# A change to a kernel

A Trainium2 kernel in raw Bass. Each change is traced through the code before it is run; then its result is given, and at the end why.

## The inputs

From the reference program:

~~~python
D_MODEL = 1024
BATCH = 1
SEQ = 1024
DEPTH = 2
DEC_BATCH = 8
DEC_SEQ = 16
PAST_LEN = 128
CHUNK = 64
N_MIXERS = 2
N_A = (DEPTH + 1) // 2
N_B = DEPTH // 2
H_A = 4
DK = D_MODEL // (2 * H_A)
DV = D_MODEL // H_A
QK_W = H_A * DK
V_W = H_A * DV
A_PROJ = 2 * QK_W + 2 * V_W + 2 * H_A
GATE_CAP = 15.0
F_BIAS = 3.0
MLP_CHUNK = 128
G_B = 4
MLP_INNER = 2 * D_MODEL
DG = MLP_INNER // G_B
D_FF = -(-8 * D_MODEL // (3 * 256)) * 256
EPS = 1e-6
kernel_name = 'hybrid_mlstm_chunkmlp_stream_step'
_drawn_inputs = setup_inputs
def setup_inputs(seed: int = 0) -> dict:
    key = jax.random.key(seed)
    ks = jax.random.split(key, 24)
    f32 = jnp.float32
    nrm = lambda k, s, sc: jax.random.normal(k, s, f32) * sc
    a_b_gate = jnp.concatenate([
        nrm(ks[8], (N_A, H_A), 0.1),
        F_BIAS + nrm(ks[9], (N_A, H_A), 0.5)], axis=-1)
    return {
        'x_prompt': nrm(ks[0], (BATCH, SEQ, D_MODEL), 1.0),
        'x_sample': nrm(ks[1], (DEC_BATCH, DEC_SEQ, D_MODEL), 1.0),
        'state_C': nrm(ks[2], (DEC_BATCH, N_A, H_A, DV, DK), 0.1),
        'state_n': nrm(ks[3], (DEC_BATCH, N_A, H_A, DK), 0.5),
        'state_m': nrm(ks[4], (DEC_BATCH, N_A, H_A), 0.5),
        'g_mix': 1.0 + nrm(ks[5], (DEPTH, D_MODEL), 0.02),
        'g_ffn': 1.0 + nrm(ks[6], (DEPTH, D_MODEL), 0.02),
        'g_final': 1.0 + nrm(ks[7], (D_MODEL,), 0.02),
        'a_w_in': nrm(ks[10], (N_A, D_MODEL, A_PROJ), D_MODEL ** -0.5),
        'a_b_gate': a_b_gate,
        'a_g_out': 1.0 + nrm(ks[11], (N_A, V_W), 0.02),
        'a_w_out': nrm(ks[12], (N_A, V_W, D_MODEL), V_W ** -0.5),
        'b_w_in': nrm(ks[13], (N_B, D_MODEL, 2 * MLP_INNER), D_MODEL ** -0.5),
        'b_g_v': 1.0 + nrm(ks[14], (N_B, MLP_INNER), 0.02),
        'b_w_s': nrm(ks[15], (N_B, G_B, MLP_CHUNK, MLP_CHUNK), MLP_CHUNK ** -0.5),
        'b_b_s': 1.0 + nrm(ks[16], (N_B, G_B, MLP_CHUNK), 0.02),
        'b_w_out': nrm(ks[17], (N_B, MLP_INNER, D_MODEL), MLP_INNER ** -0.5),
        'f_w_gu': nrm(ks[18], (DEPTH, D_MODEL, 2 * D_FF), D_MODEL ** -0.5),
        'f_w_down': nrm(ks[19], (DEPTH, D_FF, D_MODEL), D_FF ** -0.5),
    }
def setup_inputs(seed=0):
    import zlib
    import numpy as np
    out = dict(_drawn_inputs(seed))
    spreads = {}
    factors = {'g_ffn': 2.974, 'g_final': 2.865, 'a_g_out': 4.658, 'b_g_v': 2.786, 'b_b_s': 5.418}
    for name, (base, spread) in spreads.items():
        noise = np.random.default_rng([zlib.crc32(name.encode()), seed]).standard_normal(out[name].shape)
        drawn = base * np.exp(spread * noise) if base else spread * noise
        out[name] = __import__('jax').numpy.asarray(drawn.astype(out[name].dtype))
    for name, factor in factors.items():
        out[name] = (out[name] * factor).astype(out[name].dtype)
    return out
~~~

## The kernel

This version passes the check below. Parts that the changes do not touch are left out, as marked.

~~~python
from contextlib import ExitStack
import concourse.bass as bass
import concourse.mybir as mybir
from concourse.alu_op_type import AluOpType as ALU
ACT = mybir.ActivationFunctionType
F32 = mybir.dt.float32
F32R = mybir.dt.float32r
AX_X = mybir.AxisListType.X
P = 128
D = 1024
KD = D // P
SEQ = 1024
DEC_B, DEC_S = 8, 16
NT = (SEQ + DEC_B * DEC_S) // P
NP = SEQ // P
TOK = NT * P
NG = 3
TG = TOK // NG
TPG = NT // NG
H, DK, DV = 4, 128, 256
QK_W, V_W = H * DK, H * DV
A_PROJ = 2 * QK_W + 2 * V_W + 2 * H
CAP = 15.0
INNER = 2 * D
NF = INNER // P
G_B = 4
FPG = NF // G_B
# ... lines 28 to 31 left out
G_OUT, G_MIX, G_FFN, G_FINAL, G_V, G_ALL = 0, KD, 3 * KD, 5 * KD, 6 * KD, 6 * KD + NF
Q_A, Q_M, Q_WI, Q_EMT, Q_WS, Q_DECAY, NQ = 0, 1, 2, 3, 4, 5, 6
class WeightPhase:
# ... lines 35 to 39 left out
    def count(self, i, u, add=0):
        return i * self.n + (self.base + u + add)
    def raw(self, u):
        return (self.base + u) % 2
    def loads(self, i, u):
        return i * (self.n // 2) + ((self.base + u) // 2 + 1)
N_FFN = D_FF // (2 * P)
W_GATES = WeightPhase(None, 1, [0], [5])
W_HEADS = WeightPhase(W_GATES, H, [2, 1, 0, 2, 0, 2, 1, 0], [3, 3, 3, 3, 2, 2, 5, 3])
W_FFN0 = WeightPhase(W_HEADS, N_FFN, [2, 1, 0, 2, 1, 0], [3] * 6)
W_BV = WeightPhase(W_FFN0, NF // 4, [2, 1, 0, 1], [3, 2, 3, 2])
W_BU = WeightPhase(W_BV, NF // 4, [2, 1, 0, 1], [3, 2, 3, 2])
# ... lines 52 to 57 stand in the diff
def ticket(name, k=0):
    return [t for t, x in enumerate(TICKETS) if x == name][k]
def taken(t):
    mine = TICKETS[t] in BY_ACT
    return sum((x in BY_ACT) == mine for x in TICKETS[:t + 1])
NTICK = len(TICKETS)
N_ACT = sum(x in BY_ACT for x in TICKETS)
N_DVE = NTICK - N_ACT
def build(nc, x_prompt, x_sample, state_C, state_n, state_m, g_mix, g_ffn, g_final,
          a_w_in, a_b_gate, a_g_out, a_w_out, b_w_in, b_g_v, b_w_s, b_b_s, b_w_out,
          f_w_gu, f_w_down,
          y_prompt, y_sample, C_prompt, n_prompt, m_prompt, C_sample, n_sample, m_sample, v_rows):
    ctx = ExitStack()
    with ctx:
        def sb(name, shape, dt=F32, stack=ctx):
            return stack.enter_context(nc.sbuf_tensor(name, shape, dt))
        def sem(name):
            return ctx.enter_context(nc.semaphore(name))
# ... lines 76 to 79 left out
        ident = sb("ident", [P, P])
# ... lines 81 to 86 left out
        with ExitStack() as part:
            xn_hi = sb("xn_hi", [P, KD, TOK], F32R, part)
            xn_lo = sb("xn_lo", [P, KD, TOK], F32R, part)
        with ExitStack() as part:
            x_in = sb("x_in", [P, NT, D], F32, part)
            gain_rows = sb("gain_rows", [G_ALL, P], F32, part)
        with ExitStack() as part:
# ... lines 94 to 150 left out
        with ExitStack() as part:
# ... lines 152 to 155 left out
            sq_f = sb("sq_f", [P, KD, TG], F32, part)
            ssum_f = sb("ssum_f", [P, 2, TOK], F32, part)
            rstd_f = sb("rstd_f", [P, TOK], F32, part)
        with ExitStack() as part:
            vs = sb("vs", [P, NT, NF, P], F32, part)
        with ExitStack() as part:
            p_lo = sb("p_lo", [P, NT, NF, P], F32R, part)
# ... lines 163 to 168 stand in the diff
                w_s_smp = sb("w_s_smp", [P, G_B, P], F32, sub)
# ... lines 170 to 179 stand in the diff
        row_buf = [w_s_in[:, :, :].rearrange("p g s -> p (g s)"), t_b[:, :, :].rearrange("p a t -> p (a t)")[:, 0:RQ]]
        ps = [ctx.enter_context(nc.psum_tensor(f"ps{b}", [P, 512], F32)) for b in range(8)]
        def bank(b, n=TG):
            return ps[b % 8][:, 0:n]
        const_ok = sem("const_ok")
        x_loaded = [sem(f"x_loaded{g}") for g in range(NG)]
        rows_loaded = sem("rows_loaded")
# ... lines 187 to 190 left out
        hi_split, split, used = sem("hi_split"), sem("units_split"), sem("units_used")
# ... lines 192 to 195 left out
        dve_step = sem("dve_step")
# ... lines 197 to 212 left out
        s_scaled = [sem(f"s_scaled{x}") for x in range(2)]
        g_silu = [sem(f"g_silu{x}") for x in range(2)]
        h_full = [sem(f"h_full{x}") for x in range(2)]
        h_his = [sem(f"h_his{x}") for x in range(2)]
        h_los = [sem(f"h_los{x}") for x in range(2)]
        d_mm = [sem(f"d_mm{x}") for x in range(2)]
        d_add = [sem(f"d_add{x}") for x in range(2)]
        bv_scaled, bu_scaled = sem("bv_scaled"), sem("bu_scaled")
# ... lines 221 to 227 stand in the diff
        bu_mm, bu_gelu, bu_gate, bu_bias = sem("bu_mm"), sem("bu_gelu"), sem("bu_gate"), sem("bu_bias")
        ps_hi, ps_lo = sem("ps_hi"), sem("ps_lo")
        bo_mm, bo_add = sem("bo_mm"), sem("bo_add")
        yt_pe, yt_act, yt_dve = sem("yt_pe"), sem("yt_act"), sem("yt_dve")
        block = ctx.enter_context(nc.Block())
        def tok(t, g):
            return t[..., g * TG:(g + 1) * TG]
# ... lines 235 to 237 left out
        def _(sp):
            for g in range(NG):
                for c in range(TPG * g, TPG * g + TPG):
                    src = x_prompt[0, c * P:(c + 1) * P, :] if c < NP else x_sample.rearrange("b s d -> (b s) d")
                    sp.dma_start(x_in[:, c, :], src).then_inc(x_loaded[g], 16)
                if g == 0:
                    for at, src, n in ((G_MIX, g_mix.rearrange("l (k p) -> (l k) p", p=P), 2 * KD),
# ... lines 245 to 247 left out
                                       (G_V, b_g_v.rearrange("l (k p) -> (l k) p", p=P), NF)):
                        sp.dma_start(gain_rows[at:at + n, :], src).then_inc(rows_loaded, 16)
            def load(phase, i, u, src, width=P):
                if phase is not W_GATES:
                    sp.wait_ge(split, phase.count(i, u, -1))
                r = phase.raw(u)
                dst = w_raw[r][:, :, 0:width]
                if len(src.shape) == 2:
                    dst = w_raw[r][:, :, :].rearrange("p k n -> p (k n)")
                sp.dma_start(dst, src).then_inc(raw_loaded[r], 16)
            a_in = a_w_in[0].rearrange("(k p) n -> p k n", p=P)
            sp.wait_ge(raw_clear, 1)
            load(W_GATES, 0, 0, a_in[:, :, A_PROJ - 2 * H:A_PROJ], 2 * H)
            sp.dma_start(m_in[:, :], state_m[:, 0, :].unsqueeze(1).to_broadcast([DEC_B, DEC_S, H]))\
                .then_inc(small_loaded, 16)
            sp.dma_start(g_bias[:, :], a_b_gate.rearrange("l (g o) -> (l g) o", o=1)).then_inc(small_loaded, 16)
# ... lines 264 to 268 left out
            sp.wait_ge(gate_dve, 6)
            sp.dma_start(m_prompt[0], m_out[0:1, 0, :]).then_inc(stored, 16)
            sp.dma_start(m_sample[:, 0, :], m_out[0:P:DEC_S, 1, :]).then_inc(stored, 16)
            with sp.Fori(0, H) as h:
                for u, col in enumerate((h * DK, h * DK + QK_W)):
                    load(W_HEADS, h, u, a_in[:, :, bass.ds(col, P)])
                sp.wait_ge(c_stored, h * (16 * 5) + 1)
                for j in range(2):
                    sp.dma_start(c_nat[:, j, :, :], c_in[bass.ds(h, 1), j].rearrange("o v b d -> (o v) b d"))\
                        .then_inc(c_loaded, 16)
                sp.dma_start(n_nat[:, :], n_in[bass.ds(h, 1)].rearrange("o b d -> (o b) d")).then_inc(n_loaded, 16)
                for u in range(2, 6):
                    at = 2 * QK_W + (u % 2) * P + (V_W if u >= 4 else 0)
                    load(W_HEADS, h, u, a_in[:, :, bass.ds(h * DV + at, P)])
                for u in range(6, 8):
                    load(W_HEADS, h, u, a_out[bass.ds(h * 2 + (u - 6), 1)].rearrange("o p n -> (o p) n"))
                sp.wait_ge(t_act, h * N_ACT + taken(ticket("cfin")))
                sp.dma_start(C_prompt[0, 0].rearrange("h (j v) d -> h v j d", j=2)[bass.ds(h, 1)]
                             .rearrange("o v j d -> (o v) j d"), c_out[:, 0:2, :]).then_inc(c_stored, 16)
                sp.dma_start(n_prompt[0, 0].rearrange("h (d o) -> h d o", o=1)[bass.ds(h, 1)]
                             .rearrange("a d o -> (a d) o"), c_out[:, 2, 0:1]).then_inc(c_stored, 16)
                sp.wait_ge(t_dve, h * N_DVE + taken(ticket("un")))
                for j in range(2):
                    sp.dma_start(c_to[bass.ds(h, 1), j].rearrange("o v b d -> (o v) b d"), c_nat[:, j, :, :])\
                        .then_inc(c_stored, 16)
                sp.dma_start(n_to[bass.ds(h, 1)].rearrange("o b d -> (o b) d"), n_nat[:, :]).then_inc(c_stored, 16)
            def ffn(layer, phase):
                gu = f_w_gu[layer].rearrange("(k p) n -> p k n", p=P)
                down = f_w_down[layer].rearrange("(k p) n -> k p n", p=P)
                with sp.Fori(0, N_FFN) as i:
                    for c in range(2):
                        load(phase, i, 2 * c, gu[:, :, bass.ds(i * (2 * P) + c * P, P)])
                        load(phase, i, 2 * c + 1, gu[:, :, bass.ds(i * (2 * P) + (D_FF + c * P), P)])
                    for c in range(2):
                        load(phase, i, 4 + c, down[bass.ds(i * 2 + c, 1)].rearrange("o p n -> (o p) n"))
            ffn(0, W_FFN0)
            b_in = b_w_in[0].rearrange("(k p) n -> p k n", p=P)
# ... lines 306 to 316 stand in the diff
                    sp.wait_ge(row_stored[q % 2], 16)
                sp.dma_start(row_buf[q % 2], b_g_v[0:1, q * RQ:(q + 1) * RQ].to_broadcast([P, RQ]))\
                    .then_inc(gv_loaded[q % 2], 16)
            def store_rows(q):
                sp.wait_ge(gv_done, q + 1)
                sp.dma_start(v_rows.rearrange("b l s f -> (b l s) f")[:, q * RQ:(q + 1) * RQ], row_buf[q % 2])\
                    .then_inc(row_stored[q % 2], 16)
            load_gain(0)
            load_gain(1)
            for q in range(4):
                store_rows(q)
                if q < 2:
                    load_gain(q + 2)
# ... lines 330 to 338 stand in the diff
                    load(W_BO, i, u, b_out[u % 2][:, :, bass.ds(i * (2 * P) + (u // 2) * P, P)])
            ffn(1, W_FFN1)
            for c in range(NT):
                sp.wait_ge(yt_act, c + 1)
                sp.wait_ge(yt_dve, c + 1)
                dst = y_prompt[0, c * P:(c + 1) * P, :] if c < NP else y_sample.rearrange("b s d -> (b s) d")
                sp.dma_start(dst, y_out[:, c, :]).then_inc(stored, 16)
            sp.wait_ge(c_stored, 16 * 5 * H + 1)
            sp.wait_ge(stored, 16 * (2 + NT))
        @block.gpsimd
        def _(pool):
            n = 0
            def link(ins):
                nonlocal n
                n += 1
                ins.then_inc(pool_step, 1)
                pool.wait_ge(pool_step, n)
            nc.gpsimd.memset(w_raw[0][:, :, :], 0.0).then_inc(raw_clear, 1)
            link(nc.gpsimd.memset(ident[:, :], 0.0))
            link(nc.gpsimd.affine_select(out=ident[:, :], in_=ident[:, :], compare_op=ALU.not_equal, fill=1.0,
# ... lines 359 to 365 left out
            for dst, src in ((tri_s, tri), (blk, ones)):
                link(nc.gpsimd.affine_select(out=by_stream(dst[:, :]), in_=by_stream(src[:, :]), compare_op=ALU.is_ge,
                                             fill=0.0, base=0, pattern=[[-DEC_S, DEC_B], [0, DEC_S]],
                                             channel_multiplier=1))
            link(nc.gpsimd.affine_select(out=by_stream(blk[:, :]), in_=by_stream(blk[:, :]), compare_op=ALU.is_ge,
                                         fill=0.0, base=DEC_S - 1, pattern=[[DEC_S, DEC_B], [0, DEC_S]],
# ... lines 372 to 392 left out
            nc.gpsimd.drain().then_inc(const_ok, 1)
            def split_unit(phase, i, u):
                r, s = phase.raw(u), phase.slots[u]
                pool.wait_ge(used, phase.count(i, u, 1 + FREE_UNITS - phase.back[u]))
# ... lines 397 to 400 left out
                pool.wait_ge(hi_split, phase.count(i, u, 1))
                nc.gpsimd.tensor_tensor(w_lo[s][:, :, :], w_raw[r][:, :, :], w_hi[s][:, :, :].bitcast(F32),
                                        ALU.subtract).then_inc(split, 1)
# ... lines 404 to 423 left out
        def _(pe):
            for _ in range(FREE_UNITS - 1):
                pe.drain().then_inc(used, 1)
# ... lines 427 to 438 left out
            def unit_piece(phase, u, g, b):
                hi, lo = xn(g)
                return passes(bank(b), phase.slots[u], range(KD), hi, lo, True, True, g == 0)
# ... lines 442 to 452 left out
            def widen(k, src):
                for g in range(NG):
# ... lines 455 to 457 left out
                    pe.matmul(bank(7 - g % 2), ones[:, :], src(g), start=True, stop=True).then_inc(r_wide, 1)
# ... lines 459 to 474 left out
            pe.transpose(ps[2][:, 0:G_ALL], gain_rows[:, :], ident[0:G_ALL, 0:G_ALL]).then_inc(xt_pe, 1)
# ... lines 476 to 478 left out
            pe.wait_ge(split, 1)
# ... lines 480 to 499 left out
            pe.transpose(ps[6][:, 0:H * NT], aT[0:H * NT, P:2 * P], ident[0:H * NT, 0:H * NT]).then_inc(gate_pe, 1)
# ... lines 501 to 511 left out
            with pe.Fori(0, H) as h:
                hi, lo = xn(0)
                for u in range(5):
                    pe.wait_ge(split, W_HEADS.count(h, u, 1))
                    for g in range(NG):
# ... lines 517 to 525 left out
                        if 0 <= n < 9:
                            turn = n
                            if n < 3:
                                pe.wait_ge(a_evac, h * 6 + 3 + n + 1)
                                src = tok(kT[:, :], n)
                            else:
                                pe.wait_ge(a_vtmp, h * 6 + (n - 3) + 1)
                                src = v_tmp[:, (n % 2) * TG:(n % 2 + 1) * TG]
# ... lines 534 to 581 left out
                pe.transpose(ps[t % 8][:, 0:DEC_B], n_nat[:, :], ident[0:DEC_B, 0:DEC_B]).then_inc(t_pe, 1)
# ... lines 583 to 600 left out
                pe.wait_ge(t_dve, h * N_DVE + taken(ticket("u", NP - 1)))
# ... lines 602 to 618 left out
                pe.wait_ge(split, W_HEADS.count(h, 5, 1))
                def o_piece(g):
                    t = ticket("o", g)
                    wait_bank(t)
                    unit_piece(W_HEADS, 5, g, t).then_inc(t_pe, 1)
# ... lines 624 to 638 left out
                pe.wait_ge(split, W_HEADS.count(h, 7, 1))
# ... lines 640 to 652 left out
            def ffn(layer, phase, n, k):
                gm, um, gs, hf, hl, dm, da = (x[layer] for x in (g_mm, u_mm, g_silu, h_full, h_los, d_mm, d_add))
                def body(i):
                    first = type(i) is int
                    for c in range(2):
                        pe.wait_ge(split, phase.count(i, 2 * c, 1))
# ... lines 659 to 667 left out
                        pe.wait_ge(split, phase.count(i, 2 * c + 1, 1))
# ... lines 669 to 679 left out
                    pe.wait_ge(split, phase.count(i, 5, 1))
                    for g in range(NG):
                        pe.wait_ge(hl, i * 6 + 3 + g + 1)
                        for j in range(KD):
# ... lines 684 to 690 left out
                            for a in range(2):
                                ins = passes(bank(m % 6), phase.slots[4 + a], [j], lambda k: tok(hg_hi[:, a, :], g),
                                             lambda k: tok(hg_lo[:, a, :], g), a == 0, a == 1,
# ... lines 694 to 696 left out
                with pe.Fori(1, N_FFN) as i:
                    body(i)
            ffn(0, W_FFN0, 1, 0)
            def v_turn(i, m):
                pe.wait_ge(bv_gelu, i * 12 + m + 1)
                if type(i) is not int or m >= 2:
                    pe.wait_ge(bv_tok, i * 12 + (m - 1))
                for c in range(TPG):
                    ins = pe.transpose(bank(6 + m % 2)[:, c * P:(c + 1) * P],
                                       t_b[:, m % 2, c * P:(c + 1) * P], ident[:, :])
                ins.then_inc(bv_tr, 1)
            for _ in range(2):
                pe.drain().then_inc(bv_tr, 1)
            for n in range(12):
                u, g = n // 3, n % 3
                if g == 0:
                    pe.wait_ge(split, W_BV.count(0, u, 1))
# ... lines 714 to 717 left out
                if n >= 6:
                    pe.wait_ge(bv_gelu, n - 6 + 1)
                unit_piece(W_BV, u, g, n % 6).then_inc(bv_mm, 1)
                if n == 3:
                    row_sums(2)
                if n == 4:
                    widen(1, lambda g: sq_f[:, g, :])
                    pe.wait_ge(r_ready, NG * 2)
# ... lines 726 to 732 stand in the diff
                    for g in range(NG):
# ... lines 734 to 773 stand in the diff
                    pe.wait_ge(split, W_BO.count(i, u, 1))
                    for g in range(NG):
                        pe.wait_ge(ps_lo, FPG // 2 * (NG * a + g + 1))
                        if a == 0:
                            pe.wait_ge(bo_add, i * 6 + 3 * j + g + 1)
                        ins = passes(bank(3 * j + g), W_BO.slots[u], range(KD),
                                     lambda k: tok(p_hi[:, KD * a + k, :], g),
# ... lines 781 to 785 left out
            for c in range(NT):
                for half in range(2):
# ... lines 788 to 794 left out
                    for k in range(4):
                        ins = pe.transpose(ps[t % 8][:, k * P:(k + 1) * P],
                                           x_gain[:, 4 * half + k, c * P:(c + 1) * P], ident[:, :])
                    ins.then_inc(yt_pe, 1)
        @block.scalar
        def _(act):
            def norm0():
                for g in range(NG):
                    if g:
                        act.wait_ge(n_lo, KD * g)
                    act.activation(sq_a[:, :, :], tok(xT[:, :, :], g), ACT.Square).then_inc(squared, 1)
                    act.wait_ge(mean_sq, g + 1)
                    act.activation(rstd_a[:, :], bank(6 + g % 2), ACT.Sqrt, bias=eps_t[:, :], scale=1.0 / D)\
                        .then_inc(rooted, 1)
                    for k in range(KD):
                        act.wait_ge(xn_full, KD * g + k + 1)
                        act.activation(tok(xn_hi[:, k, :], g), sq_a[:, k, :], ACT.Copy).then_inc(n_hi, 1)
            def norm(n, gain, added, base, late=None):
                done = 0
                for g in range(NG):
                    for k in range(KD):
                        act.wait_ge(added, base + KD * g + k + 1)
                        out, says = (xn_hi, n_hi) if n < 4 else (x_gain, n_full)
                        act.activation(tok(out[:, k, :], g), tok(xT[:, k, :], g), ACT.Copy,
                                       scale=gains[:, gain + k:gain + k + 1]).then_inc(says, 1)
                    if late is None or g == NG - 1:
                        if late is not None:
                            late()
                        while done <= g:
                            if done:
                                act.wait_ge(summed, NG * n + done)
                            act.activation(sq_f[:, :, :], tok(xT[:, :, :], done), ACT.Square).then_inc(squared, 1)
# ... lines 827 to 839 left out
            for g in range(NG):
                act.wait_ge(gt_mm, g + 1)
                if g == 0:
                    act.wait_ge(small_loaded, 32)
                    act.activation(g_bias[:, :], g_bias[:, :], ACT.Copy, scale=1.0 / CAP).then_inc(act_step, 1)
                    act.wait_ge(act_step, 1)
                act.activation(tok(gT[0:2 * H, :], g), bank(g)[0:2 * H, :], ACT.Tanh, bias=g_bias[:, :],
                               scale=1.0 / CAP).then_inc(gt_act, 1)
            act.wait_ge(gt_scaled, 2)
            act.activation(small[:, 1, :, :], small[:, 1, :, :], ACT.Exp, scale=-1.0).then_inc(act_step, 1)
            act.wait_ge(act_step, 2)
            act.activation(small[:, 1, :, :], small[:, 1, :, :], ACT.Ln, bias=ones[:, 0:1]).then_inc(gate_act, 1)
# ... lines 852 to 854 left out
            act.drain().then_inc(c_stored, 1)
            with act.Fori(0, H) as h:
                for g in range(NG):
                    act.wait_ge(a_mm, h * 15 + g + 1)
                    act.activation(tok(qT[:, :], g), bank(g), ACT.Copy, scale=float(DK) ** -0.5).then_inc(a_evac, 1)
                for g in range(NG):
                    act.wait_ge(a_mm, h * 15 + 3 + g + 1)
                    act.activation(tok(kT[:, :], g), bank(3 + g), ACT.Copy).then_inc(a_evac, 1)
                for n in range(6):
                    act.wait_ge(a_tr, h * 9 + 3 + n + 1)
                    g, j = n % 3, n // 3
                    act.activation(v_tok[:, g * TPG:(g + 1) * TPG, j * P:(j + 1) * P], tiles(bank(6 + (3 + n) % 2)),
                                   ACT.Copy).then_inc(a_vtok, 1)
                for g in range(NG):
                    act.wait_ge(a_mm, h * 15 + 12 + g + 1)
                    act.activation(tok(sig_o[:, 0, :], g), bank(g), ACT.Sigmoid).then_inc(a_sig, 1)
# ... lines 871 to 874 left out
                for k in range(4):
                    t = ticket("ctr", k)
                    act.wait_ge(t_pe, h * NTICK + t + 1)
                    act.activation(c_smp[:, 2 * k:2 * k + 2, 0:DV],
                                   ps[t % 8][:, :].rearrange("p (b v) -> p b v", b=2), ACT.Copy).then_inc(t_act, 1)
                t = ticket("nt")
                act.wait_ge(t_pe, h * NTICK + t + 1)
                act.activation(c_smp[:, :, DV], ps[t % 8][:, 0:DEC_B], ACT.Copy).then_inc(t_act, 1)
                t = ticket("cfin")
                act.wait_ge(t_dve, h * N_DVE + taken(ticket("u", NP - 1)))
                act.wait_ge(c_stored, h * 80 + 1)
                act.activation(c_out[:, 2, 0:1], state[:, NP, DV:DV + 1], ACT.Copy).then_inc(act_step, 1)
                act.wait_ge(t_pe, h * NTICK + t + 1)
                act.activation(c_out[:, 0:2, :], ps[t % 8][:, 0:DV].rearrange("p (j v) -> p j v", j=2), ACT.Copy)\
# ... lines 889 to 896 left out
                act.activation(nstat[:, 3, :], nstat[:, 2, :], ACT.Sqrt, bias=eps_t[:, :], scale=1.0 / DV)\
                    .then_inc(a_sqrt, 1)
                for g in range(NG):
                    t = ticket("o", g)
                    act.wait_ge(t_pe, h * NTICK + t + 1)
                    act.activation(tok(sig_o[:, 1, :], g), bank(t), ACT.Sigmoid).then_inc(t_act, 1)
            def ffn(layer):
                with act.Fori(0, N_FFN) as i:
# ... lines 905 to 908 left out
            norm(1, G_FFN, wd_add, 6 + 24 * (H - 1), lambda: act.wait_ge(c_stored, 80 * H + 1))
            ffn(0)
            norm(2, G_MIX + KD, d_add[0], 6 + 24 * (N_FFN - 1))
            with act.Fori(0, NF // 4) as i:
                for n in range(12):
                    act.wait_ge(bv_scaled, i * 12 + n + 1)
                    act.wait_ge(bv_tr, i * 12 + n + 1)
# ... lines 916 to 931 stand in the diff
                    act.activation(bank(n % 6), bank(n % 6), ACT.Gelu_apprx_tanh).then_inc(bu_gelu, 1)
            act.wait_ge(bu_gate, 6 + 12 * (NF // 4))
            for a, g, q in P_ORDER:
                for f in range(4 * q, 4 * q + 4):
                    ins = act.activation(tiles(tok(p_hi[:, f, :], g)), vs[:, g * TPG:(g + 1) * TPG, f, :], ACT.Copy)
                ins.then_inc(ps_hi, 1)
            act.wait_ge(bo_add, 6 + NG * KD)
# ... lines 939 to 942 left out
            for c in range(NT):
                act.wait_ge(yt_pe, 2 * c + 2)
                act.activation(y_out[:, c, D // 2:D], ps[(2 * c + 1) % 8][:, :], ACT.Copy, scale=r_tok[:, c:c + 1]).then_inc(yt_act, 1)
        @block.vector
        def _(dve):
            n_link = 0
            def link(ins):
                nonlocal n_link
                n_link += 1
                ins.then_inc(dve_step, 1)
                dve.wait_ge(dve_step, n_link)
            def norm0():
                for g in range(NG):
# ... lines 956 to 961 left out
                    for k in range(KD + 1):
                        if k < KD:
                            dve.scalar_tensor_tensor(sq_a[:, k, :], tok(xT[:, k, :], g),
                                                     gains[:, G_MIX + k:G_MIX + k + 1], rstd_a[:, :],
                                                     ALU.mult, ALU.mult).then_inc(xn_full, 1)
                        if k >= 1:
                            dve.wait_ge(n_hi, KD * g + k)
                            dve.tensor_tensor(tok(xn_lo[:, k - 1, :], g), sq_a[:, k - 1, :],
                                              tok(xn_hi[:, k - 1, :], g).bitcast(F32), ALU.subtract).then_inc(n_lo, 1)
# ... lines 971 to 979 left out
            def widen(k, dst, buf, buffers):
                for g in range(NG):
                    if g >= buffers:
                        dve.wait_ge(r_wide, NG * k + g - buffers + 1)
                    dve.tensor_tensor(tiles(buf(g)), ident[:, :].unsqueeze(1).to_broadcast([P, TPG, P]),
                                      r_tok[:, g * TPG:(g + 1) * TPG].unsqueeze(2).to_broadcast([P, TPG, P]),
                                      ALU.mult).then_inc(r_diag, 1)
                for g in range(NG):
                    dve.wait_ge(r_wide, NG * k + g + 1)
                    dve.tensor_copy(tok(dst[:, :], g), bank(7 - g % 2)).then_inc(r_ready, 1)
# ... lines 990 to 1005 left out
            for c in range(NT):
                dve.wait_ge(xt_pe, 2 * c + 1)
                dve.tensor_copy(xT[:, 0:4, c * P:(c + 1) * P],
                                ps[(2 * c) % 8][:, :].rearrange("p (k t) -> p k t", k=4)).then_inc(xt_dve, 1)
            dve.wait_ge(xt_pe, 2 * NT + 1)
            dve.tensor_copy(gains[:, :], ps[2][:, 0:G_ALL]).then_inc(xt_dve, 1)
# ... lines 1012 to 1016 left out
            dve.tensor_scalar(gT[0:2 * H, :], gT[0:2 * H, :], CAP, None, ALU.mult).then_inc(gt_scaled, 1)
# ... lines 1018 to 1034 left out
            dve.tensor_copy(cm, ps[6][:, 0:H * NT].rearrange("p (h c) -> p h c", h=H)).then_inc(gate_dve, 1)
# ... lines 1036 to 1056 left out
            dve.drain().then_inc(gt_scaled, 1)
# ... lines 1058 to 1068 left out
            dve.drain().then_inc(gate_dve, 1)
            HS = 24
            base = n_link
            for _ in range(6):
                dve.drain().then_inc(wd_add, 1)
            dve.drain().then_inc(a_fac, 1)
            with dve.Fori(0, H) as h:
                step = 0
                def hlink(ins):
                    nonlocal step
                    step += 1
                    ins.then_inc(dve_step, 1)
                    dve.wait_ge(dve_step, h * HS + (base + step))
# ... lines 1082 to 1102 left out
                dve.tensor_tensor(k_blk, k_tok[:, NP, :].unsqueeze(1).to_broadcast([P, DEC_B, DK]),
                                  b_mem[:, :].unsqueeze(2).to_broadcast([P, DEC_B, DK]), ALU.mult).then_inc(a_kb, 1)
                eye = ident[:, :].unsqueeze(1).to_broadcast([P, NT, P])
                dve.tensor_tensor(diag, eye, q(Q_M).to_broadcast([P, NT, P]), ALU.mult).then_inc(a_diag, 1)
                dve.tensor_tensor(diag2, eye, q(Q_WI).to_broadcast([P, NT, P]), ALU.mult).then_inc(a_diag, 1)
# ... lines 1108 to 1123 left out
                for g in range(NG):
                    t = ticket("wib", g)
                    dve.wait_ge(t_pe, h * NTICK + ticket("wib", NG - 1) + 1)
                    dve.tensor_tensor(tok(qw[:, :], g), tok(qT[:, :], g), bank(t), ALU.mult).then_inc(t_dve, 1)
                dve.wait_ge(t_dve, h * N_DVE + taken(ticket("wib", NG - 1)))
                for g in range(NG):
# ... lines 1130 to 1133 left out
                    dve.tensor_tensor(part, part, tiles(bank(t)), ALU.mult).then_inc(t_dve, 1)
                hlink(dve.memset(state[:, 0, :], 0.0))
                for c in range(NP):
                    t = ticket("u", c)
                    dve.wait_ge(t_pe, h * NTICK + t + 1)
                    dve.scalar_tensor_tensor(state[:, c + 1, :], state[:, c, :], cur[:, Q_DECAY, c:c + 1],
                                             bank(t, DV + 1), ALU.mult, ALU.add).then_inc(t_dve, 1)
# ... lines 1141 to 1153 left out
                dve.scalar_tensor_tensor(n_nat[:, :], n_nat[:, :], nstat[0:DEC_B, 5, 0:1], ps[t % 8][0:DEC_B, 0:DK],
                                         ALU.mult, ALU.add).then_inc(t_dve, 1)
# ... lines 1156 to 1160 left out
                dve.drain().then_inc(a_dve, 1)
# ... lines 1162 to 1174 left out
                dve.tensor_tensor(t2, t2, r, ALU.mult).then_inc(a_sqrt, 1)
# ... lines 1176 to 1180 left out
                for g in range(NG):
                    for j in range(2):
# ... lines 1183 to 1187 left out
                        dve.scalar_tensor_tensor(buf, bank(t), g_h[:, j:j + 1], tok(sig_o[:, j, :], g),
                                                 ALU.mult, ALU.mult).then_inc(t_dve, 1)
# ... lines 1190 to 1193 left out
                for n in range(24):
                    g, j = n // KD, n % KD
                    dve.wait_ge(wd_mm, h * 24 + n + 1)
                    dve.tensor_tensor(tok(xT[:, j, :], g), tok(xT[:, j, :], g), bank(n % 6), ALU.add).then_inc(wd_add, 1)
# ... lines 1198 to 1200 left out
            n_link = base + HS * H
            def ffn(layer, n, k):
                for _ in range(6):
                    dve.drain().then_inc(d_add[layer], 1)
                norm(n, G_FFN + KD * layer, k, rstd_f)
                with dve.Fori(0, N_FFN) as i:
                    for c in range(2):
                        for g in range(NG):
                            m = 3 * c + g
                            dve.wait_ge(g_mm[layer], i * 6 + m + 1)
                            dve.tensor_tensor(bank(g), bank(g), tok(rstd_f[:, :], g), ALU.mult)\
                                .then_inc(g_scaled[layer], 1)
                        for g in range(NG):
# ... lines 1214 to 1216 left out
                            dve.tensor_tensor(silu[:, c, g, :], silu[:, c, g, :], tok(rstd_f[:, :], g), ALU.mult)\
# ... lines 1218 to 1220 left out
                            dve.tensor_tensor(buf, silu[:, c, g, :], bank(3 + g), ALU.mult).then_inc(h_full[layer], 1)
                            dve.wait_ge(h_full[layer], i * 6 + m + 1)
                            dve.tensor_copy(tok(hg_hi[:, c, :], g), buf).then_inc(h_his[layer], 1)
                            dve.wait_ge(h_his[layer], i * 6 + m + 1)
                            dve.tensor_tensor(tok(hg_lo[:, c, :], g), buf, tok(hg_hi[:, c, :], g).bitcast(F32),
                                              ALU.subtract).then_inc(h_los[layer], 1)
                    for m in range(24):
                        g, j = m // KD, m % KD
                        dve.wait_ge(d_mm[layer], i * 24 + m + 1)
                        dve.tensor_tensor(tok(xT[:, j, :], g), tok(xT[:, j, :], g), bank(m % 6), ALU.add)\
# ... lines 1231 to 1264 stand in the diff
            for t_ in (tri, tri_s):
# ... lines 1266 to 1293 stand in the diff
                    u, g = n // 3, n % 3
                    piece = vs[:, g * TPG:(g + 1) * TPG, bass.ds(i * 4 + u, 1), :].rearrange("p c o t -> p c (o t)")
                    buf = t_b[:, n % 2, :]
                    gain = gains[:, bass.ds(i * 4 + (G_V + u), 1)]
                    pr = bias_b[:, bass.ds(i, 1), :]
                    sm = pr[:, :, 0:DEC_S].to_broadcast([P, DEC_B, DEC_S])
                    if g < NG - 1:
                        ins = dve.scalar_tensor_tensor(tiles(buf), piece, gain, pr.to_broadcast([P, TPG, P]),
                                                       ALU.mult, ALU.add)
                    else:
                        dve.scalar_tensor_tensor(tiles(buf)[:, 0:2, :], piece[:, 0:2, :], gain,
                                                 pr.to_broadcast([P, 2, P]), ALU.mult, ALU.add)
                        ins = dve.scalar_tensor_tensor(
                            tiles(buf)[:, 2, :].rearrange("p (b s) -> p b s", b=DEC_B),
                            piece[:, 2, :].rearrange("p (b s) -> p b s", b=DEC_B), gain, sm, ALU.mult, ALU.add)
                    ins.then_inc(bu_bias, 1)
                    dve.wait_ge(bu_mm, i * 12 + n + 1)
                    dve.tensor_tensor(bank(n % 6), bank(n % 6), tok(rstd_b[:, :], g), ALU.mult).then_inc(bu_scaled, 1)
                    dve.wait_ge(bu_bias, i * 12 + n + 1)
                    dve.wait_ge(bu_gelu, i * 12 + n + 1)
                    dve.tensor_tensor(piece, tiles(buf), tiles(bank(n % 6)), ALU.mult).then_inc(bu_gate, 1)
            for _ in range(6):
                dve.drain().then_inc(bo_add, 1)
            dve.wait_ge(bu_gate, 6 + 12 * (NF // 4))
            for n, (a, g, q) in enumerate(P_ORDER):
                dve.wait_ge(ps_hi, n + 1)
                for f in range(4 * q, 4 * q + 4):
                    ins = dve.tensor_tensor(p_lo[:, g * TPG:(g + 1) * TPG, f, :], vs[:, g * TPG:(g + 1) * TPG, f, :],
                                            tiles(tok(p_hi[:, f, :], g)).bitcast(F32), ALU.subtract)
                ins.then_inc(ps_lo, 1)
            with dve.Fori(0, KD // 2) as i:
                for n in range(6):
                    j, g = n // 3, n % 3
                    dve.wait_ge(bo_mm, i * 6 + n + 1)
                    out = tok(xT[:, :, :], g)[:, bass.ds(i * 2 + j, 1), :].rearrange("p o t -> p (o t)")
# ... lines 1329 to 1333 left out
            for c in range(NT):
                dve.wait_ge(yt_pe, 2 * c + 1)
                dve.tensor_scalar(y_out[:, c, 0:D // 2], ps[(2 * c) % 8][:, :], r_tok[:, c:c + 1], None, ALU.mult).then_inc(yt_dve, 1)
# ... lines 1337 to 1356 left out
~~~

## The check

Each version is built for the chip and then run in the instruction-level simulator with its race detector on. The run must end, and the outputs must be finite and agree with the reference within bounds. A version can fail by a data race, a semaphore race, a deadlock, NaN or inf, wrong values, a read of memory that it has not written, or a refusal by the build. The simulator fills memory that was never written with NaN and refuses most reads of bytes that still belong to an earlier tile. The race detector takes semaphore waits and drains, with what follows from them, as order. Queue order serves between TensorE's matmuls and transposes, except in the row-tile case below; on another engine it does not order a compute instruction's write after an earlier compute instruction's read, whatever the distance. It also counts as data races, when nothing orders them, two engines on one PSUM bank and 32-partition quadrant, reads included; two matmuls from different row tiles of one tiling mode into one bank and quadrant; and two Pool instructions in which different Q7 cores both read or both write the same 16 partitions, the cores being counted from each operand's start partition. A wait on an engine's compute instruction covers its earlier compute instructions. Most reads of SBUF or PSUM bytes last written under another tensor's name are refused, padding included.

## Change 1, to the kernel above

~~~diff
--- before.py
+++ after.py
@@ -52,6 +52,8 @@
 W_BO = WeightPhase(W_BU, KD // 2, [2, 0, 2, 0], [2] * 4)
 W_FFN1 = WeightPhase(W_BO, N_FFN, [1, 2, 0, 1, 2, 0], [3] * 6)
 P_ORDER = [(a, g, q) for a in range(2) for g in range(NG) for q in range(FPG // 2 * a, FPG // 2 * (a + 1))]
+LN_DVE = [NP, 0, 2, 4, 6]
+LN_ACT = [1, 3, 5, 7]
 TICKETS = (["mb"] * 3 + ["wib"] * 3 + ["s"] * 3 + ["ctr"] * 4 + ["nt"] + ["u"] * NP + ["us"] * 4 + ["un", "cfin"]
            + ["pv"] * NT + ["o"] * 2 + ["ht"] * 2 + ["o"] + ["ht"] * 4)
 BY_ACT = {"ctr", "nt", "cfin", "o"}
@@ -163,6 +165,8 @@
             with ExitStack() as sub:
                 bias_b = sb("bias_b", [P, G_B, P], F32, sub)
             with ExitStack() as sub:
+                stat = sb("stat", [P, NT, NF // 4, 6], F32, sub)
+            with ExitStack() as sub:
                 w_s_in = sb("w_s_in", [P, G_B, P], F32, sub)
             hold_b = sb("hold_b", [P, G_B * P], F32, part)
             with ExitStack() as sub:
@@ -170,10 +174,8 @@
             t_b = sb("t_b", [P, 2, TG], F32, part)
             with ExitStack() as sub:
                 mix = sb("mix", [P, 2, G_B, P], F32, sub)
-            with ExitStack() as sub:
-                stat = sb("stat", [P, NT, 4, 6], F32, sub)
                 mv = sb("mv", [P, NT, 2], F32, sub)
-                rs_v = sb("rs_v", [P, NT, 2], F32, sub)
+                rs_v = sb("rs_v", [P, NT, 3], F32, sub)
             with ExitStack() as sub:
                 rstd_b = sb("rstd_b", [P, TOK], F32, sub)
         RQ = INNER // 4
@@ -221,7 +223,9 @@
         bv_mm, bv_gelu, bv_tr, bv_tok = sem("bv_mm"), sem("bv_gelu"), sem("bv_tr"), sem("bv_tok")
         b_loaded, b_mixed = sem("b_loaded"), sem("b_mixed")
         bw_tr, bw_copied, mix_ok = sem("bw_tr"), sem("bw_copied"), sem("mix_ok")
-        ln_stat, ln_root, ln_done = sem("ln_stat"), sem("ln_root"), sem("ln_done")
+        ln_stat, ln_root, ln_scale = sem("ln_stat"), sem("ln_root"), sem("ln_scale")
+        ln_dve, ln_act = sem("ln_dve"), sem("ln_act")
+        bv_stat = sem("bv_stat")
         mx_mm, mx_act, mx_dve = sem("mx_mm"), sem("mx_act"), sem("mx_dve")
         gv_loaded, row_stored = ([sem(f"{x}{r}") for r in range(2)] for x in ("gv_loaded", "row_stored"))
         gv_done = sem("gv_done")
@@ -306,11 +310,18 @@
             with sp.Fori(0, NF // 4) as i:
                 for u in range(4):
                     load(W_BV, i, u, b_in[:, :, bass.ds(i * (4 * P) + (INNER + u * P), P)])
+            def load_u(i, u):
+                load(W_BU, i, u, b_in[:, :, bass.ds(i * (4 * P) + u * P, P)])
+            load_u(0, 0)
+            load_u(0, 1)
+            sp.wait_ge(ln_stat, 1)
+            sp.dma_start(w_s_in[:, :, :], b_w_s[0].rearrange("g t s -> t g s")).then_inc(b_loaded, 16)
             sp.wait_ge(bv_tr, 2 + 12 * (NF // 4))
-            sp.dma_start(w_s_in[:, :, :], b_w_s[0].rearrange("g t s -> t g s")).then_inc(b_loaded, 16)
             for b in range(DEC_B):
                 sp.dma_start(w_s_smp[b * DEC_S:(b + 1) * DEC_S, :, 0:DEC_S],
                              b_w_s[0, :, 0:DEC_S, 0:DEC_S].rearrange("g t s -> t g s")).then_inc(b_loaded, 16)
+            load_u(0, 2)
+            load_u(0, 3)
             sp.wait_ge(bw_copied, 2)
             def load_gain(q):
                 if q >= 2:
@@ -330,9 +341,9 @@
             sp.wait_ge(row_stored[0], 32)
             sp.dma_start(bias_b[:, :, :], b_b_s.unsqueeze(0).to_broadcast([P, 1, G_B, P])
                          .rearrange("p o g t -> p (o g) t")).then_inc(b_mixed, 16)
-            with sp.Fori(0, NF // 4) as i:
+            with sp.Fori(1, NF // 4) as i:
                 for u in range(4):
-                    load(W_BU, i, u, b_in[:, :, bass.ds(i * (4 * P) + u * P, P)])
+                    load_u(i, u)
             b_out = b_w_out[0].rearrange("(a k p) n -> a p k n", a=2, p=P)
             with sp.Fori(0, KD // 2) as i:
                 for u in range(4):
@@ -726,7 +737,6 @@
                 for m in range(min(2 * (n - 5), n - 1), min(2 * (n - 4), n)):
                     if n >= 5:
                         v_turn(0, m)
-            v_turn(0, 11)
             with pe.Fori(1, NF // 4) as i:
                 for u in range(4):
                     pe.wait_ge(split, W_BV.count(i, u, 1))
@@ -734,40 +744,51 @@
                         n = 3 * u + g
                         pe.wait_ge(bv_gelu, i * 12 + (n - 5))
                         unit_piece(W_BV, u, g, n % 6).then_inc(bv_mm, 1)
-                        if n >= 1:
+                        if n == 0:
+                            v_turn(i - 1, 11)
+                        else:
                             v_turn(i, n - 1)
-                v_turn(i, 11)
+            def u_piece(i, n):
+                u, g = n // 3, n % 3
+                if g == 0:
+                    pe.wait_ge(split, W_BU.count(i, u, 1))
+                pe.wait_ge(bu_gate, i * 12 + (n + 1))
+                unit_piece(W_BU, u, g, n % 6).then_inc(bu_mm, 1)
+            for n in range(6):
+                pe.wait_ge(bv_gelu, 12 * (NF // 4) - 6 + n + 1)
+                u_piece(0, n)
+                if n == 0:
+                    v_turn(NF // 4 - 1, 11)
             pe.wait_ge(b_loaded, 16 * (1 + DEC_B))
-            pe.wait_ge(bv_gelu, 12 * (NF // 4))
+            pe.wait_ge(bv_tok, 12 * (NF // 4))
             pe.wait_ge(bw_copied, 1)
             for a, src in enumerate((w_s_in, w_s_smp)):
                 for g in range(G_B):
-                    ins = pe.transpose(ps[a][:, g * P:(g + 1) * P], src[:, g, :], ident[:, :])
+                    ins = pe.transpose(ps[6 + a][:, g * P:(g + 1) * P], src[:, g, :], ident[:, :])
                 ins.then_inc(bw_tr, 1)
             pe.wait_ge(mix_ok, 1)
-            pe.wait_ge(bv_tok, 12 * (NF // 4))
             for c in range(NT):
-                pe.wait_ge(ln_done, c + 1)
+                if c in LN_ACT:
+                    pe.wait_ge(ln_act, LN_ACT.index(c) + 1)
+                else:
+                    pe.wait_ge(ln_dve, LN_DVE.index(c) + 1)
                 for q in range(4):
                     t = 4 * c + q
-                    if t >= 8:
-                        pe.wait_ge(mx_act if t % 2 else mx_dve, (t - 8) // 2 + 1)
+                    if t >= 2:
+                        pe.wait_ge(mx_act if t % 2 else mx_dve, t // 2)
                     for k in range(FPG):
                         f = FPG * q + k
-                        ins = pe.matmul(ps[t % 8][:, k * P:(k + 1) * P], vs[:, c, f, :], mix[:, c // NP, q, :],
+                        ins = pe.matmul(ps[6 + t % 2][:, k * P:(k + 1) * P], vs[:, c, f, :], mix[:, c // NP, q, :],
                                         start=True, stop=True)
                     ins.then_inc(mx_mm, 1)
             pe.wait_ge(mx_act, 2 * NT)
             pe.wait_ge(mx_dve, 2 * NT)
             widen(2, lambda g: t_b[:, g % 2, :])
-            with pe.Fori(0, NF // 4) as i:
-                for u in range(4):
-                    pe.wait_ge(split, W_BU.count(i, u, 1))
-                    for g in range(NG):
-                        n = 3 * u + g
-                        pe.wait_ge(bu_gate, i * 12 + n + 1)
-                        ins = unit_piece(W_BU, u, g, n % 6)
-                        ins.then_inc(bu_mm, 1)
+            for n in range(6, 12):
+                u_piece(0, n)
+            with pe.Fori(1, NF // 4) as i:
+                for n in range(12):
+                    u_piece(i, n)
             with pe.Fori(0, KD // 2) as i:
                 for u in range(4):
                     j, a = u // 2, u % 2
@@ -916,16 +937,21 @@
                     act.activation(t_b[:, n % 2, :], bank(n % 6), ACT.Gelu_apprx_tanh).then_inc(bv_gelu, 1)
             act.wait_ge(ln_stat, 1)
             act.activation(rs_v[:, :, 0], mv[:, :, 1], ACT.Sqrt, bias=eps_t[:, :]).then_inc(ln_root, 1)
+            act.wait_ge(ln_scale, 1)
+            for c in LN_ACT:
+                tile = vs[:, c, :, :].rearrange("p f t -> p (f t)")
+                act.activation(tile, tile, ACT.Identity, scale=rs_v[:, c, 1:2], bias=rs_v[:, c, 2:3])\
+                    .then_inc(ln_act, 1)
+            act.wait_ge(ln_act, len(LN_ACT))
             for c in range(NT):
-                for q in range(4):
+                for q in range(1, 4, 2):
                     t = 4 * c + q
-                    if t % 2:
-                        act.wait_ge(mx_mm, 4 * c + 4)
-                        if c == NP:
-                            act.wait_ge(gv_done, 4)
-                        act.activation(vs[:, c, FPG * q:FPG * (q + 1), :],
-                                       ps[t % 8][:, :].rearrange("p (f t) -> p f t", f=FPG), ACT.Copy)\
-                            .then_inc(mx_act, 1)
+                    act.wait_ge(mx_mm, t + 1)
+                    if c == NP:
+                        act.wait_ge(gv_done, 4)
+                    act.activation(vs[:, c, FPG * q:FPG * (q + 1), :],
+                                   ps[6 + t % 2][:, :].rearrange("p (f t) -> p f t", f=FPG), ACT.Copy)\
+                        .then_inc(mx_act, 1)
             with act.Fori(0, NF // 4) as i:
                 for n in range(12):
                     act.wait_ge(bu_scaled, i * 12 + n + 1)
@@ -1231,34 +1257,41 @@
                             .then_inc(d_add[layer], 1)
             ffn(0, 1, 0)
             norm(2, G_MIX + KD, 1, rstd_b)
+            for _ in range(6):
+                dve.drain().then_inc(bu_gate, 1)
+            vrow = vs[:, :, :, :].rearrange("p c f t -> p c (f t)")
             with dve.Fori(0, NF // 4) as i:
+                def scale_v(n):
+                    dve.wait_ge(bv_mm, i * 12 + n + 1)
+                    dve.tensor_tensor(bank(n % 6), bank(n % 6), tok(rstd_b[:, :], n % 3), ALU.mult)\
+                        .then_inc(bv_scaled, 1)
+                scale_v(0)
                 for n in range(12):
                     u, g = n // 3, n % 3
-                    dve.wait_ge(bv_mm, i * 12 + n + 1)
-                    dve.tensor_tensor(bank(n % 6), bank(n % 6), tok(rstd_b[:, :], g), ALU.mult).then_inc(bv_scaled, 1)
+                    if n < 11:
+                        scale_v(n + 1)
                     dve.wait_ge(bv_tr, i * 12 + n + 3)
                     dve.tensor_copy(vs[:, g * TPG:(g + 1) * TPG, bass.ds(i * 4 + u, 1), :].rearrange("p c o t -> p c (o t)"),
                                     tiles(bank(6 + n % 2))).then_inc(bv_tok, 1)
-            dve.wait_ge(bv_tok, 12 * (NF // 4))
-            vrow = vs[:, :, :, :].rearrange("p c f t -> p c (f t)")
-            for c in range(NT):
-                for q4 in range(4):
-                    ins = dve.bn_stats(stat[:, c, q4, :], vrow[:, c, q4 * 512:(q4 + 1) * 512])
-            link(ins)
+                dve.wait_ge(bv_tok, i * 12 + 12)
+                for c in range(NT):
+                    ins = dve.bn_stats(stat[:, c, bass.ds(i, 1), :].rearrange("p o s -> p (o s)"),
+                                       vrow[:, c, bass.ds(i * (4 * P), 4 * P)])
+                ins.then_inc(bv_stat, 1)
+            dve.wait_ge(bv_stat, NF // 4)
+            dve.wait_ge(bv_gelu, 12 * (NF // 4))
             for c in range(NT):
                 ins = dve.bn_aggr(mv[:, c, :], stat[:, c, :, :].rearrange("p q s -> p (q s)"))
             ins.then_inc(ln_stat, 1)
             dve.wait_ge(ln_root, 1)
             link(dve.reciprocal(rs_v[:, :, 1], rs_v[:, :, 0]))
-            for c in range(NT):
+            dve.scalar_tensor_tensor(rs_v[:, :, 2], mv[:, :, 0], -1.0, rs_v[:, :, 1], ALU.mult, ALU.mult)\
+                .then_inc(ln_scale, 1)
+            for c in LN_DVE:
                 dve.tensor_scalar(vrow[:, c, :], vrow[:, c, :], mv[:, c, 0:1], rs_v[:, c, 1:2], ALU.subtract, ALU.mult)\
-                    .then_inc(ln_done, 1)
+                    .then_inc(ln_dve, 1)
             dve.wait_ge(b_loaded, 16 * (1 + DEC_B))
-            dve.wait_ge(ln_done, NT)
-            dve.tensor_copy(mix[:, 0, :, 0:DEC_S], w_s_smp[:, :, 0:DEC_S])
-            dve.drain().then_inc(dve_step, 1)
-            n_link += 1
-            dve.wait_ge(dve_step, n_link)
+            link(dve.tensor_copy(mix[:, 0, :, 0:DEC_S], w_s_smp[:, :, 0:DEC_S]))
             for b in range(DEC_B):
                 ins = dve.tensor_copy(w_s_smp[:, :, b * DEC_S:(b + 1) * DEC_S], mix[:, 0, :, 0:DEC_S])
             ins.then_inc(bw_copied, 1)
@@ -1266,28 +1299,30 @@
                 link(dve.tensor_scalar(t_[:, :], t_[:, :], 0.0, None, ALU.is_equal))
             for k, t_ in enumerate((tri, tri_s)):
                 dve.wait_ge(bw_tr, k + 1)
-                ins = dve.tensor_tensor(mix[:, k, :, :], ps[k][:, :].rearrange("p (g t) -> p g t", g=G_B),
+                ins = dve.tensor_tensor(mix[:, k, :, :], ps[6 + k][:, :].rearrange("p (g t) -> p g t", g=G_B),
                                         t_[:, :].unsqueeze(1).to_broadcast([P, G_B, P]), ALU.mult)
                 link(ins)
             dve.drain().then_inc(bw_copied, 1)
             dve.drain().then_inc(mix_ok, 1)
+            def gain_rows_of_v(q):
+                dve.wait_ge(gv_loaded[q % 2], 16 * (q // 2 + 1))
+                dve.wait_ge(ln_dve, 1)
+                dve.tensor_tensor(row_buf[q % 2], vrow[:, NP, q * RQ:(q + 1) * RQ], row_buf[q % 2], ALU.mult)\
+                    .then_inc(gv_done, 1)
             for c in range(NT):
+                if c in (3, 7):
+                    gain_rows_of_v(c // 4 * 2)
+                    gain_rows_of_v(c // 4 * 2 + 1)
                 if c == NP:
-                    for q in range(4):
-                        dve.wait_ge(gv_loaded[q % 2], 16 * (q // 2 + 1))
-                        dve.tensor_tensor(row_buf[q % 2], vrow[:, NP, q * RQ:(q + 1) * RQ], row_buf[q % 2], ALU.mult)\
-                            .then_inc(gv_done, 1)
                     dve.wait_ge(gv_done, 4)
-                for q4 in range(0, 4, 2):
-                    t = 4 * c + q4
-                    dve.wait_ge(mx_mm, 4 * c + 4)
-                    dve.tensor_copy(vs[:, c, FPG * q4:FPG * (q4 + 1), :],
-                                    ps[t % 8][:, :].rearrange("p (f t) -> p f t", f=FPG)).then_inc(mx_dve, 1)
+                for q in range(0, 4, 2):
+                    t = 4 * c + q
+                    dve.wait_ge(mx_mm, t + 1)
+                    dve.tensor_copy(vs[:, c, FPG * q:FPG * (q + 1), :],
+                                    ps[6 + t % 2][:, :].rearrange("p (f t) -> p f t", f=FPG)).then_inc(mx_dve, 1)
             dve.wait_ge(b_mixed, 16)
             dve.wait_ge(mx_act, 2 * NT)
             dve.wait_ge(row_stored[1], 32)
-            for _ in range(6):
-                dve.drain().then_inc(bu_gate, 1)
             widen(2, rstd_b, lambda g: t_b[:, g % 2, :], 2)
             with dve.Fori(0, NF // 4) as i:
                 for n in range(12):
~~~

### Trace

1. Hunks in order.
- `LN_DVE = [NP, 0, 2, 4, 6]` and `LN_ACT = [1, 3, 5, 7]` split the normalisation.
- `stat` moves to the `w_s_in`/`hold_b` bytes. `mv` and `rs_v` (now 3 columns) move behind `mix`.
- `ln_done` becomes `ln_dve` and `ln_act`; `ln_scale` and `bv_stat` are new.
- SP: `load_u(0, 0..3)` are hoisted, and `w_s_in` is loaded after `ln_stat`.
- PE: `v_turn(.., 11)` is delayed by one matmul piece. Six u pieces run early in banks 0-5. Weight transposes and mixing use banks 6-7.
- ACT: `Identity` on odd chunks, with evacuation per t.
- DVE: `bu_gate` drains are early, `scale_v` runs one ahead, `bn_stats` runs per trip, and gain rows come at c = 3 and 7.

2. Space. `stat` is 9*4*6*4 = 864 bytes, within 2048. `mix` 4096, `mv` 72 and `rs_v` 108 come to under 4608, the size of `rstd_b` that shares their start. Nothing grows.

3. Does `bn_aggr` write `mv` over a live `rstd_b`? The last reads are by `scale_v(11)` on DVE. The last `bn_stats` follows it and increments `bv_stat`; `dve.wait_ge(bv_stat, NF // 4)` = 4 is met only afterwards, and that wait covers the earlier reads.

4. `stat` bytes. `sp.wait_ge(ln_stat, 1)` stands before the `w_s_in` DMA, and `ln_stat` comes from the last `bn_aggr`, so the statistics have been read. Each trip writes column i and the four trips fill all 24 values per chunk. Each `bn_stats` covers 512 elements, after `dve.wait_ge(bv_tok, i * 12 + 12)`. Earlier tenants of these bytes sit in partly omitted lines; the first `bn_stats` runs after all of trip 0, thus after the PE's `r_ready` wait.

5. Does the look-ahead deadlock in trip 0? DVE does scale 0, scale 1, then needs tr 0. PE does mm 0-5, then `v_turn(0,0)` and `(0,1)`, which need gelu 0 and 1; both scales are done. At n=6 turns 2 and 3 run: gelu 2 needs scale 2, issued after copy 0; gelu 3 needs scale 3, after copy 1. At n=8 turns 6 and 7: scale 7 precedes copy 6, scale 8 needs mm 8, already issued. At n=9, 10, 11 one turn each (8, 9, 10). Copy 11 wants `bv_tr` 14, which comes in trip 1 after mm 0.

6. Middle trip i=1. mm 0 waits `bv_gelu` 7 and then `v_turn(0, 11)` waits `bv_gelu` 12 and `bv_tok` 10, so bank 7 is free of turn 9. Gelu (1,1) waits `bv_tr` 14, which is turn (0,11), so `t_b` slot 1 is free. Turn (1,0) needs scale (1,0), after `bn_stats` of trip 0, which needs only turn 11. In the last trip, turn (3,11) follows `u_piece(0, 0)`. No cycle.

7. `scale_v(1)` now reads the g=1 part of `rstd_b` right after DVE's own `tensor_copy`. Formerly the `bv_tr` wait, behind the PE's `r_ready` wait, stood between. The Trainium skill, in its Vector engine page, says the automatic DRAIN does not make a same-engine read-after-write safe. Is it ordered now? Six explicit `dve.drain().then_inc(bu_gate, 1)` stand between `norm(2, ...)` and the loop. The checker counts drains as order.

8. Those drains no longer precede `widen(2)`. DVE's last `vs` copies: PE waits `mx_dve` 18 before widening, and DVE then waits `r_wide`. `t_b` is covered by `row_stored[1]` 32. `mv`, `rs_v` and `mix` readers precede `mx_mm`, `ln_act` and `mx_act`. All are ordered.

9. In the u loop, `bu_mm` 1 is now met before `widen(2)`, so it no longer orders `rstd_b` g=0. The line with PE's bank-reuse wait is left out, but matmul g=2 reuses bank 7 of g=0 and must follow that copy; DVE's wait on `r_wide` 9 then brings that order back. For n=1, `dve.wait_ge(bu_bias, 1)` lies after an instruction behind all copies. n=2 follows too.

10. Early u pieces. Piece n waits `bv_gelu` 42+n+1, the old user of bank n, and `bu_gate` n+1 <= 6, already drained. Banks 0-5 stay untouched, since transposes, mixing and widening use 6-7. Piece 6 waits `bu_gate` 7, the first real gate, after PE has widened.

11. Weight supply. Raw loads of BU0 and BU1 precede SP's `ln_stat` wait. Each load waits for the split two units back. `load_u(0, 3)` needs BU1 split, and PE consumes BU0 without needing SP further. Slot 1 for BU1 has distance 2, slot 0 for BU2 distance 3. The increment of `used` is left out, but unit order is unchanged. The SP loop from 1 covers the rest.

12. Weight transposes. `bv_tok` 48 frees banks 6-7; `b_loaded` 144 is the full total of nine DMAs. `w_s_smp` overlies `t_b`, and `bv_tr` 50 says that PE has read all of it. The `mix` copy reads columns 0:16, written on all 128 partitions, and is linked before the in-place spread. DVE's write of `mix` k=0 follows `bw_tr` 1, behind `bw_copied` 1.

13. Normalisation. `rs_v` column 2 is -mean*rstd, so ACT computes x*rstd - mean*rstd, as DVE does. Pointer bias and scale in SBUF are legal. `ln_root`, `link` and `ln_scale` order the columns. PE's index waits: c=0 wants `ln_dve` 2, c=1 wants `ln_act` 1, c=8 wants `ln_dve` 1. Right.

14. Mixing. t=2 waits `mx_dve` 1, t=3 waits `mx_act` 1, t=35 waits `mx_act` 17. Even t is DVE in bank 6, odd t is ACT in bank 7. Evacuation t overwrites only chunks that matmul t has read.

15. Gain rows. At c=3 rows 0 and 1 need SP loads after `bw_copied` 2. At c=7 `gv_loaded` 32 follows stores 0 and 1. Chunk NP is normalised first and overwritten only after `gv_done` 4 on both engines. SP's loads for c=7 wait only for the stores of rows 0 and 1, which DVE makes at c=3, so there is no cycle.

16. Weighing. No certain fault was found. The riskiest new access is `scale_v(1)` on `rstd_b`, closed by the moved drains; next is the n=0 read after `widen(2)`, closed by the bank-7 reuse chain. The forecast is a pass, with residual risk in omitted lines and the expression `i - 1`.

Verdict before the run: it passes the check (chance of passing: 82 in 100).

### Result

The version passed the check.

## Why change 1 passed

A near version deadlocked:

~~~text
DeadlockException: Deadlock detected!
simulate(): machine quiescent with 45 timeline(s) still parked — deadlock:
  core 0 I-290: parked on SemWait { wait: SyncWait { sync_type: semaphore, id: 196, ant_name: Some("ln_stat"), wait_mode: sem_ge_imm, wait_value: Some(1), wait_reg: None }, receive_overhead_ns: 0 }
  core 0 I-4083: parked on SemWait { wait: SyncWait { sync_type: semaphore, id: 212, ant_name: Some("bu_gate"), wait_mode: sem_ge_imm, wait_value: Some(1), wait_reg: None }, receive_overhead_ns: 29 }
~~~

From that version to this one:

~~~diff
--- before.py
+++ after.py
@@ -1258,4 +1258,6 @@
             ffn(0, 1, 0)
             norm(2, G_MIX + KD, 1, rstd_b)
+            for _ in range(6):
+                dve.drain().then_inc(bu_gate, 1)
             vrow = vs[:, :, :, :].rearrange("p c f t -> p c (f t)")
             with dve.Fori(0, NF // 4) as i:
@@ -1322,6 +1324,4 @@
             dve.wait_ge(mx_act, 2 * NT)
             dve.wait_ge(row_stored[1], 32)
-            for _ in range(6):
-                dve.drain().then_inc(bu_gate, 1)
             widen(2, rstd_b, lambda g: t_b[:, g % 2, :], 2)
             with dve.Fori(0, NF // 4) as i:
~~~

The easiest place to break is the early first u piece on PE. `u_piece(0, 0)` runs `pe.wait_ge(bu_gate, i * 12 + (n + 1))`, a wait for 1, before `v_turn(NF // 4 - 1, 11)`. That turn raises `bv_tr` to 50, which DVE's last copy in trip 3 awaits through `dve.wait_ge(bv_tr, i * 12 + n + 3)` (36 + 11 + 3). Only after that copy come the last `bn_stats`, `bn_aggr` and `ln_stat`.

In this version the six `dve.drain().then_inc(bu_gate, 1)` stand before the v loop. `bu_gate` is therefore 6 before any of this, and pieces 0 to 5 ask for at most 6.

The near version had the same drains after the mixing. DVE would reach them only after `ln_stat`, while PE held back turn 11 for want of `bu_gate` 1. The two printed parked waits fit: `bu_gate` at 1 is PE's, and `ln_stat` at 1 belongs to ACT or SP, since both wait for it and the message names no engine.

Before the change the late drains were harmless, because all u pieces came after the mixing on PE. The deciding rule comes from the code: each engine runs its stream in order, so a wait must not precede the work its own increment depends on. The message confirms the stall.

The trace in hindsight. The forecast was right. Step 10 decided it: "`bu_gate` n+1 <= 6, already drained". Step 6 placed turn (3,11) after `u_piece(0, 0)` and found no cycle, but did not join this to `bu_gate`. Steps 7 and 16 credited the moved drains only with ordering `rstd_b`, so the drains' role against deadlock was never named.

Step 11 is false in "slot 0 for BU2 distance 3". `W_BV` and `W_BU` both have slots `[2, 1, 0, 1]`, so slot 0 recurs after 4 units; 3 is the entry in the second list.

Steps 9 and 11 rested partly on left-out lines: PE's bank wait in `widen` and the increments of `used`. The pass settles those doubts for the simulator, not the chip.

To carry over. When matmul pieces are hoisted ahead of the last turn of an earlier loop, check that every semaphore they wait on, initial credits included, is raised before the other engine needs that turn.
